# A change to a kernel

A Trainium2 kernel in Tile. Each change is traced through the code before it is run; then its result is given, and at the end why.

## The inputs

From the reference program:

~~~python
D_MODEL = 1024
BATCH = 1
SEQ = 1024
DEPTH = 1
CTX_LEN = 256
GRID_W = 64
RET_HEADS = 4
RET_DK = 128
RET_DV = 128
RET_QK = RET_HEADS * RET_DK
RET_V = RET_HEADS * RET_DV
DIFF_HEADS = 4
DIFF_HD = 64
DIFF_DV = 2 * DIFF_HD
DIFF_QK = DIFF_HEADS * 2 * DIFF_HD
DIFF_V = DIFF_HEADS * DIFF_DV
MIX_WIDTH = RET_V + DIFF_V
IN_COLS = 2 * RET_QK + 2 * RET_V + 2 * DIFF_QK + DIFF_V
D_FF = 2816
CONV_WIDTH = 3
CHUNK = 128
Q_BLOCK = 128
ROPE_BASE = 10000.0
EPS = 1e-6
GN_EPS = 1e-5
N_MOD = 6
kernel_name = "hybrid_retention_diffattn_dit_layer"
_drawn_inputs = setup_inputs
def setup_inputs(seed: int = 0) -> dict:
    key = jax.random.key(seed)
    ks = jax.random.split(key, 20)
    f32 = jnp.float32
    D = D_MODEL
    a = 5.0 + jnp.arange(RET_HEADS, dtype=f32)
    base_logit = jnp.log(2.0 ** a - 1.0)
    return {
        "x": jax.random.normal(ks[0], (BATCH, SEQ, D), f32),
        "c": jax.random.normal(ks[1], (BATCH, D), f32),
        "ctx": jax.random.normal(ks[2], (BATCH, CTX_LEN, D), f32),
        "c_ctx": jax.random.normal(ks[3], (D,), f32),
        "w_mod": jax.random.normal(ks[4], (DEPTH, D, N_MOD * D), f32) * (0.5 * D ** -0.5),
        "b_mod": jax.random.normal(ks[5], (DEPTH, N_MOD * D), f32) * 0.02,
        "norm1_g": 1.0 + 0.02 * jax.random.normal(ks[6], (DEPTH, D), f32),
        "w_in": jax.random.normal(ks[7], (DEPTH, D, IN_COLS), f32) * D ** -0.5,
        "ret_decay_logit": base_logit[None, None, :] + 0.1 * jax.random.normal(ks[8], (DEPTH, 2, RET_HEADS), f32),
        "ret_gn_g": 1.0 + 0.02 * jax.random.normal(ks[9], (DEPTH, 2, RET_V), f32),
        "diff_lambda": 0.1 * jax.random.normal(ks[10], (DEPTH, 4, DIFF_HD), f32),
        "diff_subln_g": 1.0 + 0.02 * jax.random.normal(ks[11], (DEPTH, DIFF_V), f32),
        "w_out": jax.random.normal(ks[12], (DEPTH, MIX_WIDTH, D), f32) * MIX_WIDTH ** -0.5,
        "norm2_g": 1.0 + 0.02 * jax.random.normal(ks[13], (DEPTH, D), f32),
        "w_up": jax.random.normal(ks[14], (DEPTH, D, 2 * D_FF), f32) * D ** -0.5,
        "conv_w": jax.random.normal(ks[15], (DEPTH, CONV_WIDTH, 2 * D_FF), f32) * CONV_WIDTH ** -0.5,
        "conv_b": 0.02 * jax.random.normal(ks[16], (DEPTH, 2 * D_FF), f32),
        "w_down": jax.random.normal(ks[17], (DEPTH, D_FF, D), f32) * D_FF ** -0.5,
        "final_g": 1.0 + 0.02 * jax.random.normal(ks[18], (D,), f32),
    }
def setup_inputs(seed=0):
    import zlib
    import numpy as np
    out = dict(_drawn_inputs(seed))
    spreads = {}
    factors = {'norm1_g': 6.214,
     'ret_gn_g': 8.0,
     'diff_lambda': 5.072,
     'diff_subln_g': 8.0,
     'norm2_g': 8.0,
     'conv_b': 8.0,
     'final_g': 2.903}
    for name, (base, spread) in spreads.items():
        noise = np.random.default_rng([zlib.crc32(name.encode()), seed]).standard_normal(out[name].shape)
        drawn = base * np.exp(spread * noise) if base else spread * noise
        out[name] = __import__('jax').numpy.asarray(drawn.astype(out[name].dtype))
    for name, factor in factors.items():
        out[name] = (out[name] * factor).astype(out[name].dtype)
    return out
~~~

## The kernel

This version passes the check below. Parts that the changes do not touch are left out, as marked.

~~~python
import itertools
from contextlib import ExitStack, nullcontext
import concourse.bass as bass
import concourse.tile as tile
from concourse import mybir
from concourse._compat import with_exitstack
F32 = mybir.dt.float32
F32R = mybir.dt.float32r
BF16 = mybir.dt.bfloat16
AF = mybir.ActivationFunctionType
ALU = mybir.AluOpType
AX = mybir.AxisListType
PSUM = bass.MemoryType.PSUM
DRAM = bass.MemoryType.DRAM
P = 128
D = 1024
KD = D // P
L = 1024
NT = L // P
# ... lines 20 to 23 left out
H = 4
DFF = 2816
NF = DFF // P
EPS = 1e-6
# ... lines 28 to 56 left out
OPS = dict(S="scores", M="least", E="exp", R="ratio", C="combine", T="turn", K="turned", V="values", O="out", Q="square", f="rstd", n="norm", Y="final", h="high", l="low")
TAU = dict(S0=0.6383, M0=1.1607, E0=1.3358, S1=0.0000, M1=0.2496, E1=0.5394, R=1.5264, C=1.9075, T0=2.7282, K0=2.9894, T1=2.0034, K1=2.3845, T2=2.5020, K2=2.8031, V0=3.2166, V1=3.3979, V2=3.4379, O=3.5960, Q=3.7453, f=4.1465, n=4.3243, Y=4.9985, h=5.1177, l=5.1770)
FORCE = (mybir.EngineType.PE, mybir.EngineType.DVE, mybir.EngineType.Activation, mybir.EngineType.SP)
def r32(ap):
    return ap.bitcast(F32)
@with_exitstack
def kernel_body(
# ... lines 64 to 74 left out
    w_out: bass.AP,
# ... lines 76 to 78 left out
):
    nc = tc.nc
    mm = nc.tensor.matmul
    kp = ctx.enter_context(tc.tile_pool(name="kp", bufs=1))
    edge = ctx.enter_context(tc.tile_pool(name="edge", bufs=1, side="right"))
    dr = ctx.enter_context(tc.tile_pool(name="dr", bufs=1, space=DRAM))
# ... lines 85 to 87 left out
        nc.vector.memset(pool.tile([P, n // 4], F32, name="pad", bufs=1), 0.0)
    pad(kp, 96)
    pad(edge, 224)
    ident = kp.tile([P, P], F32, name="ident")
    nc.sync.dma_start(out=ident, in_=consts[:, K_ID : K_ID + P])
    mhalf = kp.tile([P, 32], F32, name="mhalf")
    nc.vector.memset(mhalf, -0.5)
    ones = kp.tile([P, P], F32, name="ones")
# ... lines 96 to 102 stand in the diff
            if ins.engine not in engines:
                continue
            if ins.engine in last:
                tc.add_manual_dep(ins, last[ins.engine].name, mybir.DependencyInfo(mybir.DependencyClass.NoSync, mybir.DependencyReason.DATA), reason="order")
            last[ins.engine] = ins
    def passes(ps, lt, rt, first, last, more=False):
        lh, ll = lt
        rh, rl = rt
# ... lines 111 to 113 left out
    rqk_d = [dr.tile([P, NT, 4, P], F32, name=f"rqk{h}") for h in range(H)]
    kvg_d = [dr.tile([P, H, 4, 2, P], F32, name=f"kvg{g}") for g in range(NKT // 2)]
    ROW_KB, ROW_V, ROW_G, ROW_KF = 0, 1, 2, (3, 2)
    g1_d = dr.tile([P, D], F32, name="g1d")
    g2_d = dr.tile([P, D], F32, name="g2d")
    dq_d = [dr.tile([2, 64, 2, L], F32, name=f"dq{h}") for h in range(H)]
    dk_d = [dr.tile([2, 64, 2, LK], F32, name=f"dk{h}") for h in range(H)]
    dv_d = dr.tile([LK, 512], F32, name="dvd")
    x1_d = [dr.tile([P, D], F32, name=f"x1d{t}") for t in range(NT)]
    M = NF // 2
# ... lines 124 to 131 stand in the diff
    aload = ctx.enter_context(ExitStack())
    with ExitStack() as p1:
        pctx = p1.enter_context(ExitStack())
        late = p1.enter_context(ExitStack())
        wr = late.enter_context(tc.tile_pool(name="wr", bufs=2, side="right"))
        raws = ExitStack()
        xr = raws.enter_context(tc.tile_pool(name="xr", bufs=1, side="right"))
        hp = p1.enter_context(tc.tile_pool(name="hp", bufs=1))
        psl = p1.enter_context(ExitStack())
        psx = p1.enter_context(ExitStack())
        ps_a = psl.enter_context(tc.tile_pool(name="psa1", bufs=2, space=PSUM))
        pst = psx.enter_context(tc.tile_pool(name="pst1", bufs=3, space=PSUM))
        ps_b = psx.enter_context(tc.tile_pool(name="psb1", bufs=3, space=PSUM, side="right"))
        mm_tiles = [itertools.cycle([ps_a] * 2 + [ps_b] * 3)]
        def mm_tile(name):
            return next(mm_tiles[0]).tile([P, 512], F32, name=name, tag="mm")
# ... lines 148 to 158 left out
        n_slices = itertools.count()
        def slice_load(src):
            n = next(n_slices)
            raw = raw_pools[n % len(raw_pools)]().tile([P, 2, 512], F32, name="raw")
            nc.sync.dma_start(out=raw, in_=src)
            pool = slice_pools[n % len(slice_pools)]()
            whi = pool.tile([P, 2, 512], F32R, name="whi")
            wlo = pool.tile([P, 2, 512], F32R, name="wlo")
            return raw, whi, wlo
        def split_slice(raw, whi, wlo):
            nc.scalar.copy(whi, raw)
            nc.vector.tensor_tensor(out=wlo, in0=raw, in1=r32(whi), op=ALU.subtract)
        def stream_parts(b):
            sl = []
            def load():
                kk = len(sl)
                sl.append(slice_load(w_in[b][:, 2 * kk : 2 * kk + 2, :]))
                return sl[-1]
            def get(k, c0, c1):
                return tuple(t[:, k % 2, c0:c1] for t in sl[k // 2][1:])
            return get, load
        def stream_block(b):
            get, load = stream_parts(b)
            for _ in range(KD // 2):
                split_slice(*load())
# ... lines 184 to 192 left out
        def load_kvg(h, g, nm, r0, n, bufs=3):
# ... lines 194 to 200 left out
        def state_step(dst, prev, pu, h, d):
            if prev is None:
                nc.vector.tensor_copy(dst, pu)
            else:
                nc.vector.scalar_tensor_tensor(out=dst, in0=prev, scalar=cd[:, d * H + h : d * H + h + 1], in1=pu, op0=ALU.mult, op1=ALU.add)
# ... lines 206 to 212 left out
        class Step:
            def __init__(self, n):
# ... lines 215 to 217 left out
                qk = qks.pop(n)
# ... lines 219 to 222 left out
            def first_state(self):
# ... lines 224 to 228 left out
                for c in range(NTC):
                    dst = rt.tile([P, P], F32, name="Sf")
                    state_step(dst, prev, pu[:, c, :], self.h, 0)
                    prev = dst
# ... lines 233 to 238 left out
            def output(self):
# ... lines 240 to 249 left out
                rsqrt(self.ss, self.ss, 1.0, GN_EPS * P, 2)
# ... lines 251 to 255 left out
            def gate(self):
# ... lines 257 to 260 left out
                self.pool_ins = nc.gpsimd.tensor_tensor(out=self.y, in0=self.y, in1=self.sg, op=ALU.mult).ins
            def turn(self):
# ... lines 263 to 266 left out
                if self.t >= 4:
# ... lines 268 to 270 left out
                    if c == P:
                        nc.sync.dma_start(out=yr_d[1][:, self.h, o : o + 2 * P], in_=steps["out"][:, 0, :])
# ... lines 273 to 277 left out
                nc.vector.tensor_tensor(out=lo, in0=pt, in1=r32(hi), op=ALU.subtract)
                if c == P:
                    nc.sync.dma_start(out=yr_d[0][:, self.h, :, o : o + 2 * P], in_=r32(steps["out"]))
        steps, qks, kvgs = {}, {}, {}
        Sbs = []
        def states_before():
# ... lines 284 to 286 left out
            def ask():
                if pairs:
                    waiting.append(load_kvg(*pairs.pop(0), "b", ROW_KB, 2, bufs=5))
# ... lines 290 to 292 left out
        def states_after(seq, waiting, ask):
            kv = ahead = prev = Sb = None
            for h, c in seq + [(None, None)]:
                cur = ahead
                if c is not None:
                    if c % 2:
                        kv = waiting.pop(0)
                        ask()
                    ahead = h, c, kv[:, 0, c % 2, :], kv[:, 1, c % 2, :]
                if cur is not None:
# ... lines 303 to 305 left out
                    if cc == 1:
                        prev = None
                        Sb = sb.tile([P, NT, P], F32, name="Sb") if hc < H - 1 else rt.tile([P, NT, P], F32, name="Sb", bufs=1)
                        Sbs.append(Sb)
                    dst = rt.tile([P, P], F32, name="S0", tag="Sf") if cc == 1 else Sb[:, NT - 1 if cc == 0 else cc - 3, :]
                    state_step(dst, prev, pu, hc, 1)
                    prev = dst
                if c is not None:
                    yield
        def context_keys(h):
            steps["ctx"] = load_kvg(h, 0, "c", ROW_V, 2, 1)
        def outputs():
            n_steps = H * NT
            for n in range(-2, n_steps + 4):
# ... lines 320 to 325 left out
                yield
                if 0 <= n < n_steps:
                    steps[n].output()
                yield
# ... lines 330 to 337 left out
                yield
        side = {"g": iter(()), "rate": 0.0, "due": 0.0}
        def tick():
            side["due"] += side["rate"]
            while side["due"] >= 1.0:
                side["due"] -= 1.0
                next(side["g"], None)
# ... lines 345 to 355 left out
        def store_to(dst, func=AF.Copy, scale=1.0, c0=0, center=False):
            def fin(t, pt):
                st = ev.tile([P, 4, P], F32, name="st", bufs=3)
                nc.scalar.activation(st.rearrange("p h e -> p (h e)"), pt, func, scale=scale)
                if center:
# ... lines 361 to 363 left out
                    nc.vector.tensor_tensor(out=st, in0=st, in1=mu.unsqueeze(2).to_broadcast([P, 4, P]), op=ALU.subtract)
                nc.sync.dma_start(out=dst(c0 + t), in_=st)
# ... lines 366 to 376 left out
        def split_store(src, dst):
            n = src.shape[-1]
            hl = er.tile([P, 2, 512], F32R, name="xhl")
            nc.scalar.copy(hl[:, 0, :n], src)
            nc.vector.tensor_tensor(out=hl[:, 1, :n], in0=src, in1=r32(hl[:, 0, :n]), op=ALU.subtract)
            newest["sp"] = nc.sync.dma_start(out=dst.rearrange("m p a l -> (m p) a l"), in_=r32(hl[:, :, :n])).ins
        def rotated(pt, dst, rtab, blk, scale, col0, h, hf):
# ... lines 384 to 392 left out
            newest["dve"] = nc.vector.tensor_tensor(out=xa, in0=xa, in1=xb, op=ALU.add).ins
            c0 = col0 + hf * 512
            if blk == 32:
                split_store(xa, dst[h][:, :, :, c0 : c0 + 512])
            else:
                newest["sp"] = nc.sync.dma_start(out=dst[h][:, 4 * hf : 4 * hf + 4, :], in_=xa.rearrange("p (t l) -> p t l", l=P)).ins
# ... lines 399 to 408 left out
        def transposed(wget, dst, rtab, blk, scale, col0, order, nat=False, also=None):
# ... lines 410 to 456 left out
        def modulated2(i):
            acc = maccs.pop(i)
            if i in (0, 3):
                dst = g1_d if i == 0 else g2_d
# ... lines 461 to 479 left out
        with ExitStack() as p0:
            xp = p0.enter_context(tc.tile_pool(name="xp", bufs=1))
# ... lines 482 to 537 left out
            wget, load = stream_parts(2)
# ... lines 539 to 558 left out
            def second_half():
                rows = [xs[t] for t in range(4, 8)]
                for d in range(KD):
                    modulate(rows, d, 0, hT[0][1][:, d, :], hT[1][1][:, d, :])
                    yield
            def spare(n):
# ... lines 565 to 567 left out
            def context_rows():
                raws.close()
                cp = pctx.enter_context(tc.tile_pool(name="cp", bufs=1, side="right", reuse_waits="tile"))
                cT.extend(cp.tile([P, KD, LC], F32R, name=f"cT{a}") for a in range(2))
                for t, xt in enumerate(xc):
                    normalize(xt, t)
                    yield
                for d in range(KD):
                    modulate(xc, d, 1, cT[0][:, d, :], cT[1][:, d, :])
                    yield
# ... lines 578 to 582 left out
            raw, whi, wlo = load()
            for d in range(1, 4):
                weights(d)
            spare(SPARE[0])
# ... lines 587 to 609 left out
            nc.scalar.copy(whi[:, 0, :], raw[:, 0, :])
# ... lines 611 to 613 left out
            nc.scalar.copy(whi[:, 1, :], raw[:, 1, :])
            feature_high(0)
            nc.vector.tensor_tensor(out=wlo[:, 0, :], in0=raw[:, 0, :], in1=r32(whi[:, 0, :]), op=ALU.subtract)
# ... lines 617 to 619 left out
            spare(SPARE[1])
            for t in (2, 3):
                turned_to(t, 1, dve)
            nc.vector.tensor_tensor(out=wlo[:, 1, :], in0=raw[:, 1, :], in1=r32(whi[:, 1, :]), op=ALU.subtract)
            in_order(start)
            slices = {1: load()}
            for t in range(4, 8):
                row(t)
            part = [pool.tile([P, 512], F32, name="pn", tag="mm") for pool in (ps_a, ps_a, ps_b, ps_b)]
            xc, halves2, n_pinned = [], second_half(), None
            squared = {1: (None, 4, 5), 2: (6, None, None), 3: (7, None, None)}
            for d in range(KD):
                sq = squared.get(d, (None,) * 3)
                if d < KD - 1:
# ... lines 634 to 636 left out
                    if d in (0, 2):
                        slices[2 + d // 2] = load()
                    rw = row_out(d + 1)
                if d == 4:
                    n_pinned = len(nc.cur_bb.bb.instructions)
                    for t in range(NTC):
                        xc.append(xp.tile([P, D], F32, name=f"xc{t}"))
# ... lines 644 to 647 left out
                if d < KD - 1:
# ... lines 649 to 660 left out
                    if d in (0, 2, 4):
                        split_slice(*slices.pop(1 + d // 2))
                    for t in {2: (4, 5), 3: (6, 7)}.get(d, ()):
                        scaled1(xs[t], 2 + t)
                for t in range(1, 4):
                    value(d, t)
                    if d > 3 and t < 3:
                        next(halves2, None)
# ... lines 669 to 676 left out
        er = p1.enter_context(tc.tile_pool(name="er", bufs=2, reuse_waits="tile"))
        rp = p1.enter_context(tc.tile_pool(name="rp", bufs=1, reuse_waits="tile"))
        rc = late.enter_context(tc.tile_pool(name="rc", bufs=1, reuse_waits="tile"))
# ... lines 680 to 685 left out
        m2p = m2c.enter_context(tc.tile_pool(name="m2p", bufs=1, reuse_waits="tile"))
        raw_pools.append(lambda: m2p)
        slice_pools.append(lambda: m2p)
# ... lines 689 to 702 left out
        with tc.tile_pool(name="rc0", bufs=1) as r0:
# ... lines 704 to 707 left out
            for dst, c0, n in ((dec, K_REL, H * 2 * P), (qd, K_Q, H * 2 * P), (mk, K_M, 2 * P)):
                nc.sync.dma_start(out=dst, in_=consts[:, c0 : c0 + n].rearrange("p (h d l) -> p h d l", d=2, l=P) if dst is not mk else consts[:, c0 : c0 + n].rearrange("p (d l) -> p d l", d=2))
# ... lines 710 to 716 left out
            nc.vector.tensor_scalar(out=nlam, in0=ls[:, 1:2], scalar1=ls[:, 0:1], scalar2=LAMBDA_INIT, op0=ALU.subtract, op1=ALU.subtract)
# ... lines 718 to 752 left out
        raw_pools.pop()
        slice_pools.pop()
# ... lines 755 to 757 left out
        sb = rtx.enter_context(tc.tile_pool(name="sb", bufs=H - 1, side="right", reuse_waits="tile"))
        rt = rtx.enter_context(tc.tile_pool(name="rt", bufs=2, side="right", reuse_waits="tile"))
# ... lines 760 to 769 left out
        mm_tiles[0] = itertools.cycle([ps_a])
# ... lines 771 to 775 left out
        def loads(name, bufs=1, **kw):
            return aload.enter_context(tc.tile_pool(name=name, bufs=bufs, side="right", reuse_waits="tile", **kw))
        aq0, ak0, av, aq1, al = (loads(*args) for args in (("aq0",), ("ak0",), ("av", 2), ("aq1",), ("al", 2)))
        ak = [ak0]
        first_aT = ExitStack()
        at0 = first_aT.enter_context(tc.tile_pool(name="at0", bufs=2, side="right", reuse_waits="tile"))
        pss = {m: loads(f"pss{m}", space=PSUM) for m in (1, 0)}
        n_units = NT * H
        units = {}
        class Unit:
# ... lines 786 to 832 left out
            def rstd(self):
                nc.vector.scalar_tensor_tensor(out=self.ss, in0=self.e, scalar=EPS * P, in1=self.ss, op0=ALU.mult, op1=ALU.add)
                self.pool_ins = nc.gpsimd.tensor_tensor(out=self.ss, in0=self.ss, in1=mhalf[:, :1], op=ALU.pow)
            def norm(self):
                nc.scalar.activation(self.o, self.o, AF.Copy, scale=self.ss)
            def final(self):
                self.y = yraw("y12" if self.qt < 4 else "y22", self.h)[:, self.qt % 4 * P : (self.qt % 4 + 1) * P]
                self.py = psa.tile([P, P], F32, name="pty", tag="s", bufs=2)
                nc.tensor.transpose(self.py, self.o, ident)
            def high(self):
                nc.scalar.activation(self.y, self.py, AF.Copy, scale=self.gain)
            def low(self):
# ... lines 845 to 855 stand in the diff
        cur = {}
        def load(i):
            h, qt = divmod(i, NT)
            ms = ((1, 2), (0, 1)) if i == 0 else ((0, 2),)
            behind = iter(FIRST_LOADS if i == 0 else ())
            def spaced():
                n = next(behind, None)
                return nullcontext() if n is None else tc.issue_after(steps[n].pool_ins)
            if qt == 0:
                cur["k"] = ak[h % 2].tile([P, 2, LK], F32R, name="ks")
            if qt % 4 == 0:
                cur["q"] = (aq0, aq1)[qt // 4].tile([P, 2, 2, 4 * P], F32R, name="qhl")
            if qt % 4 == 0:
                for a in range(2):
                    with spaced():
                        nc.gpsimd.dma_start(out=cur["q"][a * 64 : (a + 1) * 64], in_=dq_d[h].rearrange("m p a l -> p a m l")[:, :, :, qt * P : (qt + 4) * P])
            if qt == 0:
                for m0, m1 in ms:
                    for a in range(2):
                        with spaced():
                            nc.gpsimd.dma_start(out=cur["k"][a * 64 : (a + 1) * 64, m0:m1], in_=dk_d[h].rearrange("m p a l -> p a m l")[:, a, m0:m1])
            if qt == 0:
                cur["v"] = av.tile([P, NKT, P], F32, name="va")
                nc.gpsimd.dma_start(out=cur["v"], in_=dv_d[:, h * P : (h + 1) * P].rearrange("(c p) e -> p c e", p=P))
            return dict(cur)
        warm = al.tile([P, 64], F32, name="warm", bufs=1)
        nc.scalar.activation(warm[:, 0:1], nlam, AF.Exp)
        fore = [load(i) for i in range(3)]
        for i in range(3):
            units[i] = Unit(i)
            vars(units[i]).update(fore[i])
        def begin(i, *todo):
            for op in todo:
                units[i].run(op)
                begun.add((i, op))
        class LastQueries:
# ... lines 892 to 912 left out
            def low(self):
                nc.vector.tensor_tensor(out=self.hl[:, 1, :], in0=self.xa, in1=r32(self.hl[:, 0, :]), op=ALU.subtract)
            def store(self):
                c0 = self.hf * 512
                nc.sync.dma_start(out=dq_d[self.h][:, :, :, c0 : c0 + 512].rearrange("m p a l -> (m p) a l"), in_=r32(self.hl))
            def copied(self):
                nc.scalar.activation(self.xa, self.pt, AF.Copy, scale=-DIFF_SCALE)
            def rotated_on_gpsimd(self):
# ... lines 921 to 924 left out
                for o, a, b, op in (
# ... lines 926 to 929 left out
                    (self.hl[:, 1, :], self.xa, r32(self.hl[:, 0, :]), ALU.subtract),
                ):
                    done.append(nc.gpsimd.tensor_tensor(out=o, in0=a, in1=b, op=op).ins)
# ... lines 933 to 943 left out
        begin(0, "R", "C")
# ... lines 945 to 956 left out
        qb.products(6, KD)
        qb.copied()
        begin(2, "E1", "S0")
        in_order(start, FORCE[:3])
        last_sum = qb.rotated_on_gpsimd()
        qb.store()
        psl.close()
    ctx_y = ctx.enter_context(ExitStack())
    opp = ctx_y.enter_context(tc.tile_pool(name="opp", bufs=1, reuse_waits="tile"))
    wrS = ExitStack()
    wrp = wrS.enter_context(tc.tile_pool(name="wrp", bufs=7, reuse_waits="tile"))
    def op_tile(tag, k, name=None):
        return opp.tile([P, 2, 512], F32R, name=name or f"op{tag}{k}", tag=f"{tag}{k}")
    def op_tiles(tag, name):
        return [op_tile(tag, k, f"{name}{k}") for k in range(4)]
    PLACES = dict(s2=0, s3=2, y12=4, y22=6)
    raw_tiles = {}
    def yraw(n, k):
        key = n, k // 2
        if key not in raw_tiles:
            raw_tiles[key] = opp.tile([P, 2, 512], F32, name=f"{n}{k // 2}", tag=f"r{PLACES[n] + k // 2}")
        return raw_tiles[key][:, k % 2, :]
# ... lines 979 to 984 stand in the diff
        def load(c):
            raws[c] = {}
            for n, half, k in (("w11", 0, c), ("w21", 0, 4 + c), ("w12", 1, c), ("w22", 1, 4 + c)):
                raws[c][n] = wrp.tile([P, 512], F32, name="woraw")
                nc.sync.dma_start(out=raws[c][n], in_=w_out[half][:, k, :])
        def op(o, a, b, f):
            nc.gpsimd.tensor_tensor(out=o, in0=a, in1=b, op=f)
        def split(o, raw, a, b, f):
            op(o[:, 0, :], a, b, f)
            yield
            op(raw, a, b, f)
# ... lines 996 to 1041 stand in the diff
        at = p2.enter_context(tc.tile_pool(name="at", bufs=2, reuse_waits="tile"))
        psa = p2.enter_context(tc.tile_pool(name="psa", bufs=1, space=PSUM, reuse_waits="tile"))
        start = len(nc.cur_bb.bb.instructions)
        order = sorted(TAU.items(), key=lambda it: it[1] % 1.0)
        for n in range(n_units + 8):
            if 2 < n < n_units:
                units[n] = Unit(n)
                vars(units[n]).update(fore[n])
            for op, t in order:
# ... lines 1051 to 1060 stand in the diff
            if n + 3 < n_units:
                with tc.issue_after(units[n - 5].pool_ins.ins) if n >= 5 else nullcontext():
                    fore.append(load(n + 3))
# ... lines 1064 to 1070 stand in the diff
    wst = ctx_r.enter_context(tc.tile_pool(name="wst", bufs=2, side="right"))
    wop = ctx_r.enter_context(tc.tile_pool(name="wop", bufs=6, side="right"))
    def split_op(src):
        hi = wop.tile([P, 4, P], F32R, name="whi")
        lo = wop.tile([P, 4, P], F32R, name="wlo")
        nc.scalar.copy(hi, src)
        nc.vector.tensor_tensor(out=lo, in0=src, in1=r32(hi), op=ALU.subtract)
        return hi, lo
    def raw_load(name, src, pool=None):
        o = (pool or wst).tile([P, KD, P], F32, name=name)
        nc.sync.dma_start(out=o, in_=src)
# ... lines 1082 to 1089 left out
    rwp = rawp.enter_context(tc.tile_pool(name="rwp", bufs=1, side="right"))
    x1lS = ExitStack()
    x1lp = x1lS.enter_context(tc.tile_pool(name="x1l", bufs=1, side="right"))
    xo = x1lS.enter_context(tc.tile_pool(name="xo", bufs=1, side="right"))
    x1 = [(x1lp if t < 4 else x1hp).tile([P, D], F32, name=f"x1_{t}") for t in range(NT)]
    raw0 = rwp.tile([P, KD, 512], F32, name="raw0")
    sm2 = rwp.tile([P, 64], F32, name="sm2")
    for t in range(NT):
        nc.sync.dma_start(out=x1[t], in_=x[t * P : (t + 1) * P, :])
    def norm2(t):
# ... lines 1100 to 1107 stand in the diff
            nc.tensor.transpose(pt[:, i * P : (i + 1) * P], x1[4 * hf + i][:, d * P : (d + 1) * P], ident)
        if on_act:
            nc.scalar.activation(raw, pt, AF.Identity, scale=m2[:, 1, d : d + 1], bias=m2[:, 0, d : d + 1])
        else:
            nc.vector.tensor_scalar(out=raw, in0=pt, scalar1=m2[:, 1, d : d + 1], scalar2=m2[:, 0, d : d + 1], op0=ALU.mult, op1=ALU.add)
    def split_to(src, tt, c):
        nc.scalar.copy(tt[c][:, 0, :], src)
        nc.vector.tensor_tensor(out=tt[c][:, 1, :], in0=src, in1=r32(tt[c][:, 0, :]), op=ALU.subtract)
    def turned0():
        for d in range(KD):
            turned(0, d, raw0[:, d, :], d % 2 == 0)
            split_to(raw0[:, d, :], (B11, B21)[d // 4], d % 4)
            yield
# ... lines 1121 to 1124 left out
    def sums_in_place(a, b):
        a1, a2, b1, b2 = a[:, 0:4, :], a[:, 4:8, :], b[:, 0:4, :], b[:, 4:8, :]
        nc.gpsimd.tensor_tensor(out=b1, in0=b1, in1=b2, op=ALU.add)
        nc.gpsimd.tensor_tensor(out=a1, in0=b1, in1=a1, op=ALU.subtract)
        nc.gpsimd.tensor_tensor(out=a2, in0=a2, in1=a1, op=ALU.subtract)
    C = 512
    left, right = slice(0, C), slice(C, D)
    with ExitStack() as p3:
        psr = p3.enter_context(tc.tile_pool(name="psr", bufs=1, space=PSUM, side="right", reuse_waits="tile"))
        pso = p3.enter_context(tc.tile_pool(name="pso", bufs=1, space=PSUM, reuse_waits="tile"))
        def others(name):
            return [(psr if r < 2 else pso).tile([P, C], F32, name=f"{name}{r}", tag=f"o{r}") for r in range(4)]
        def out_product(ps, r, y, w, first):
            rs = slice(r * P, (r + 1) * P)
            for k in range(4):
                passes(ps, (y[k][:, 0, rs], y[k][:, 1, rs]), (w[k][:, 0, :], w[k][:, 1, :]), first and k == 0, k == 3, not first)
                tick()
        def to_x1(t, cols, ps):
            nc.vector.tensor_tensor(out=x1[t][:, cols], in0=ps, in1=x1[t][:, cols], op=ALU.add)
        def split_into(o, src):
            nc.scalar.copy(o[:, 0, :], src)
            nc.vector.tensor_tensor(out=o[:, 1, :], in0=src, in1=r32(o[:, 0, :]), op=ALU.subtract)
        def c_ops(n):
            o = [wst.tile([P, 2, C], F32R, name=n, tag=("wra", "wrb")[k % 2]) for k in range(4)]
# ... lines 1149 to 1159 stand in the diff
                nc.sync.dma_start(out=o[k], in_=wt_d[n][k])
            return o
        def split_all(tag, name, srcs):
            o = op_tiles(tag, name)
# ... lines 1164 to 1176 stand in the diff
        other = others("os")
# ... lines 1178 to 1187 stand in the diff
        other = others("of")
        for r in range(4):
            out_product(other[r], r, s1o, t1o, True)
# ... lines 1191 to 1203 stand in the diff
        beside(turned0(), 0.5, -3.0)
        for r in range(4):
            out_product(chain[r], r, s3o, t3o, False)
            to_x1(4 + r, right, chain[r])
# ... lines 1208 to 1219 stand in the diff
    cmb = ctx_t.enter_context(tc.tile_pool(name="cmb", bufs=1, reuse_waits="tile"))
    psA = ctx_r.enter_context(tc.tile_pool(name="psA", bufs=4, space=PSUM, reuse_waits="tile"))
    psB = ctx_r.enter_context(tc.tile_pool(name="psB", bufs=2, space=PSUM, reuse_waits="tile"))
# ... lines 1223 to 1229 stand in the diff
        def less(o, a, b):
            nc.vector.tensor_tensor(out=o, in0=a, in1=b, op=ALU.subtract)
        for c in range(4):
            r12 = tmpT.tile([P, 512], F32, name="r12", bufs=2)
            turned(1, c, r12, True)
            b11 = raw0[:, c, :]
            less(b11, r12, b11)
            yield
            r22 = tmpT.tile([P, 512], F32, name="r22")
            turned(1, c + 4, r22, True)
            split_to(b11, T1, c)
            split_to(r22, B22, c)
            less(r12, r22, r12)
            less(b11, r22, b11)
            split_to(r12, T3, c)
            yield
        for c in range(4):
            b11, b21 = raw0[:, c, :], raw0[:, c + 4, :]
            split_to(b11, T2, c)
            less(b21, b21, b11)
            split_to(b21, T4, c)
            yield
    def bank(name, pool=None):
        return (next(bank_cycle) if pool is None else pool).tile([P, 512], F32, name=name, tag="bank")
    def first_sum(chain, second):
        ua = cmb.tile([P, L], F32, name="ua", bufs=2)
        nc.scalar.copy(ua[:, :512], chain)
        nc.vector.tensor_tensor(out=ua[:, :512], in0=second, in1=ua[:, :512], op=ALU.add)
        return ua
    def combined(j):
        a, b = raws.pop(0)
        a1, a2, b1, b2 = a[:, 0:4, :], a[:, 4:8, :], b[:, 0:4, :], b[:, 4:8, :]
        if j < NSUM:
            s3 = cmb.tile([P, 4, P], F32, name="cmb", bufs=3)
            nc.gpsimd.tensor_tensor(out=s3, in0=b2, in1=a1, op=ALU.subtract)
            return dict(p3=a2, p4=b2, p5=b1, p6=a1, p7=s3)
        s1, s2, s3 = [cmb.tile([P, 4, P], F32, name="cmb", bufs=3) for _ in range(3)]
        nc.gpsimd.tensor_tensor(out=s1, in0=b1, in1=b2, op=ALU.add)
        nc.gpsimd.tensor_tensor(out=s2, in0=s1, in1=a1, op=ALU.subtract)
        nc.gpsimd.tensor_tensor(out=s3, in0=a1, in1=b1, op=ALU.subtract)
        nc.gpsimd.tensor_tensor(out=b1, in0=a2, in1=s2, op=ALU.subtract)
        return dict(p1=a1, p2=a2, p3=b1, p4=b2, p5=s1, p6=s2, p7=s3)
    chain, second, first, fifth, third = {}, {}, {}, {}, {}
# ... lines 1273 to 1277 left out
    for j in range(NPRE):
        chain[j] = bank("chain", psA)
        product(chain[j], early[j][0], B11, True)
        second[j] = bank("second", psB)
        product(second[j], early[j][1], B21, True)
        if j < 2:
            split_ahead += [split_op(ops[i][("p5", "p3")[j]]) for i in range(NSUM)]
            first[j] = first_sum(chain[j], second[j])
    pstS.close()
    psC = ctx_r.enter_context(tc.tile_pool(name="psC", bufs=2, space=PSUM, side="right"))
    for j, pool in enumerate((psA, psC)):
        fifth[j] = bank("fifth", pool)
        product(fifth[j], split_ahead[j], T1, True)
    for j, pool in enumerate((psB, psC)):
        third[j] = bank("third", pool)
        product(third[j], split_ahead[NSUM + j], B22, True)
# ... lines 1294 to 1296 left out
    bank_cycle = itertools.cycle([psC] * 2 + [psB] * 2 + [psA] * 4)
    with ExitStack() as p4:
        up = p4.enter_context(tc.tile_pool(name="up", bufs=2, side="right", reuse_waits="tile"))
# ... lines 1300 to 1309 left out
        third_b = p4.enter_context(tc.tile_pool(name="third_b", bufs=1, side="right", reuse_waits="tile"))
        raws.append(up_load(NSUM))
        held = {}
        def down_operands(j, g):
# ... lines 1314 to 1317 left out
            if not odd:
                s34 = up.tile([P, 2, 512], F32, name="s34", bufs=1)
                nc.vector.tensor_tensor(out=s34[:, 0, :], in0=lo, in1=hi, op=ALU.subtract)
# ... lines 1321 to 1325 left out
            nc.vector.tensor_tensor(out=s21[:, 0, :], in0=s21[:, 1, :], in1=held["lo"], op=ALU.subtract)
            eng.dma_start(out=a_d[1][m], in_=s21)
            nc.vector.tensor_tensor(out=held["s34"][:, 1, :], in0=lo, in1=s21[:, 0, :], op=ALU.subtract)
            eng.dma_start(out=a_d[2][m], in_=held["s34"])
        class Block:
            def __init__(self, j):
# ... lines 1332 to 1334 left out
                if j < NPRE:
                    self.chain = chain[j]
                if j in first:
                    self.ua, self.third, self.fifth = first[j], third[j], fifth[j]
            def split(self, *ps):
                for p in ps:
                    self.halves[p] = split_op(self.ops[p])
            def op(self, p):
                if p not in self.halves:
                    self.split(p)
                return self.halves.pop(p)
            def begin(self):
                j = self.j
                if j >= NPRE:
                    self.chain, second[j] = bank("chain"), bank("second")
                    product(self.chain, self.op("p1"), B11, True)
                    product(second[j], self.op("p2"), B21, True)
                if j not in first:
                    self.ua = first_sum(self.chain, second[j])
                self.ub = up.tile([P, L], F32, name="ub")
            def sixth(self):
                product(self.chain, self.op("p6"), T2, False)
            def sixth_out(self):
                return nc.scalar.copy(self.ua[:, 512:], self.chain).ins
# ... lines 1359 to 1363 left out
            def fifth_new(self):
                self.third = self.fifth = bank("third")
                product(self.third, self.op("p5"), T1, True)
            def seventh(self):
                product(self.chain, self.op("p7"), T3, False)
            def seventh_out(self):
                nc.scalar.copy(self.ub[:, 512:], self.chain)
                nc.vector.tensor_tensor(out=self.ub[:, 512:], in0=self.fifth, in1=self.ub[:, 512:], op=ALU.add)
            def fourth(self):
                product(self.chain, self.op("p4"), T4, False)
            def fourth_out(self):
                nc.scalar.copy(self.ub[:, :512], self.chain)
            def middle(self, other):
                self.sixth()
                copied = self.sixth_out()
                if self.j == 3:
                    with tc.issue_after(copied):
                        other.left_middle()
                    other.left_sides()
                with tc.issue_after(copied) if self.j < 6 else nullcontext():
                    other.right_middle()
                    other.silu()
                other.right_sides()
                other.multiplied()
# ... lines 1388 to 1390 left out
            def end(self):
                product(self.third, self.op("p3"), B22, False)
# ... lines 1393 to 1411 left out
        raws.append(up_load(NSUM + 1))
# ... lines 1413 to 1416 left out
        b0.split("p6")
        b1.split("p6")
        b0.sixth()
        b0.split("p7", "p4")
# ... lines 1421 to 1423 left out
        b1.split("p7", "p4")
# ... lines 1425 to 1433 left out
        b2.ua = first_sum(b2.chain, second[2])
        b2.split("p6")
# ... lines 1436 to 1439 left out
        b2.split("p5", "p7")
        b3 = Block(3)
        b3.split("p1")
# ... lines 1443 to 1446 left out
        b3.split("p2")
# ... lines 1448 to 1461 left out
        for j in range(3, NF):
            if j + 1 < NF:
                raws.append(up_load(j + 1))
# ... lines 1465 to 1475 left out
        def split1(src):
            hi, lo = split_op(src.rearrange("p (a b) -> p a b", b=P))
# ... lines 1478 to 1483 left out
        for m in range(2):
            pa = flat(raw_load("wra", a_d[0][m].rearrange("p c (a b) -> p (c a) b", b=P)))
            pb = wst.tile([P, KD, P], F32, name="wrb")
            for r in range(2):
                nc.sync.dma_start(out=pb[:, 4 * r : 4 * r + 4, :], in_=w_down[2 * m + r][:, :C].rearrange("p (a b) -> p a b", b=P))
            pb = flat(pb)
            for i, cc in enumerate((c1, c2)):
                step(cc, split1(pa[:, i * C : (i + 1) * C]), split1(pb[:, i * C : (i + 1) * C]), m == 0, False)
# ... lines 1492 to 1498 left out
    with ExitStack() as p5:
        dop = p5.enter_context(tc.tile_pool(name="dop", bufs=2, side="right", reuse_waits="tile"))
        fin = p5.enter_context(tc.tile_pool(name="fin", bufs=1, side="right", reuse_waits="tile"))
        wres = p5.enter_context(tc.tile_pool(name="wres", bufs=1, reuse_waits="tile"))
        slots = itertools.cycle(("wra", "wrb"))
        def a_pair(i, m, n=2, alone=False):
            raw = raw_load(next(slots), a_d[i][m].rearrange("p c (a b) -> p (c a) b", b=P)) if n == 2 else wst.tile([P, KD, P], F32, name=next(slots))
            if n == 1:
                nc.sync.dma_start(out=raw[:, 0:4, :], in_=a_d[i][m][:, 0, :].rearrange("p (a b) -> p a b", b=P))
            raw = flat(raw)[:, : n * C]
            if alone:
                return [split1(raw[:, c * C : (c + 1) * C]) for c in range(n)]
# ... lines 1511 to 1520 left out
        W = {}
# ... lines 1522 to 1545 left out
        def add_to(pd, r, c):
            for t in range(4):
                dst = acc[4 * r + t][:, halves[c]]
# ... lines 1549 to 1553 left out
        def gated(t, c, src=None, xt=None):
            if xt is None:
                xt = x1_half(t, c)
            dst = acc[t][:, halves[c]]
# ... lines 1558 to 1568 left out
        def scaled(t, c0, c1_):
# ... lines 1570 to 1575 left out
        for m in range(M):
            s2, s1 = a_pair(1, m)
            t1 = split1(W[m, 0, 0])
# ... lines 1579 to 1590 left out
        for m in range(M):
            s3, s4 = a_pair(2, m)
# ... lines 1593 to 1609 left out
        def right_half(t, o):
            dst = acc[t][:, C:]
            nc.vector.tensor_tensor(out=dst, in0=o, in1=dst, op=ALU.add)
            squared(t, 1)
        def gained(r):
            dst = acc[r][:, C:]
# ... lines 1616 to 1703 left out
def kernel(**inputs):
# ... lines 1705 to 1708 left out
    args = [nc.dram_tensor(n, v.shape, mybir.dt.from_np(v.dtype), kind="ExternalInput").ap() for n, v in arrays.items()]
# ... lines 1710 to 1714 left out
~~~

## The check

Each version is built for the chip and then run in the instruction-level simulator with its race detector on. The run must end, and the outputs must be finite and agree with the reference within bounds. A version can fail by a data race, a semaphore race, a deadlock, NaN or inf, wrong values, a read of memory that it has not written, or a refusal by the build. The simulator fills memory that was never written with NaN and refuses most reads of bytes that still belong to an earlier tile. Tile gives a tile its slot at its first write; tiles of one tag take their slots in the order in which the code first writes them, while other ready work may be reordered; a deadlock over slots is found when the kernel is built.

## Change 1, to the kernel above

~~~diff
--- before.py
+++ after.py
@@ -96,7 +96,7 @@
     nc.vector.memset(ones, 1.0)
     def rsqrt(out_ap, in_ap, mul, eps, n):
         nc.vector.tensor_scalar(out=out_ap, in0=in_ap, scalar1=mul, scalar2=eps, op0=ALU.mult, op1=ALU.add)
-        nc.gpsimd.tensor_tensor(out=out_ap, in0=out_ap, in1=mhalf[:, :n], op=ALU.pow)
+        return nc.gpsimd.tensor_tensor(out=out_ap, in0=out_ap, in1=mhalf[:, :n], op=ALU.pow).ins
     def in_order(start, engines=FORCE, end=None):
         last = {}
         for ins in nc.cur_bb.bb.instructions[start:end]:
@@ -124,8 +124,7 @@
     a_d = [[dr.tile([P, 2, 512], F32, name=f"ad{i}_{m}") for m in range(M)] for i in range(3)]
     a_d.append([dr.tile([P, 2, 512], F32, name=f"ad3_{m}") for m in range((M + 1) // 2)])
     yr_d = [dr.tile([P, H, 2, 512], F32, name="yrd0"), dr.tile([P, H, 512], F32, name="yrd1")]
-    wb_d = {b: [dr.tile([P, 2, 512], F32, name=f"wbd{b}{c}") for c in range(4)] for b in ("t1", "w22")}
-    wt_d = {b: [dr.tile([P, 512], F32, name=f"wtd{b}{c}") for c in range(4)] for b in ("t3", "t4")}
+    wt_d = {b: [dr.tile([P, 512], F32, name=f"wtd{b}{c}") for c in range(4)] for b in ("t1", "t2", "t3", "t4")}
     m2 = kp.tile([P, 2, KD], F32, name="m2")
     nlam = kp.tile([P, 1], F32, name="nlam")
     subg = kp.tile([P, H], F32, name="subg")
@@ -845,11 +844,11 @@
                 if self.qt == 3:
                     opb[self.h] = op_tile("b", self.h)
                     nc.scalar.copy(opb[self.h][:, 0, :], yraw("y12", self.h))
-                    later.append((opb[self.h][:, 1, :], yraw("y12", self.h), r32(opb[self.h][:, 0, :]), ALU.subtract))
+                    later.append(dict(out=opb[self.h][:, 1, :], in0=yraw("y12", self.h), in1=r32(opb[self.h][:, 0, :]), op=ALU.subtract))
                 if self.qt == 7:
                     s2, y22, y12 = (yraw(n, self.h) for n in ("s2", "y22", "y12"))
-                    later.append((s2, y22, yraw("s3", self.h), ALU.subtract))
-                    later.append((y12, y12, s2, ALU.subtract))
+                    later.append(dict(out=s2, in0=y22, in1=yraw("s3", self.h), op=ALU.subtract))
+                    later.append(dict(out=y12, in0=y12, in1=s2, op=ALU.subtract))
             def run(self, op):
                 f, *g = op
                 getattr(self, OPS[f])(*(int(x) for x in g))
@@ -979,6 +978,12 @@
     opb, later = {}, []
     u_ops, v_ops, w_ops, a_ops = {}, {}, {}, {}
     def weight_blocks():
+        for k in range(4):
+            a_ops[k] = op_tile("a", k, "y11o")
+            nc.gpsimd.dma_start(out=a_ops[k], in_=yr_d[0][:, k])
+        for k in range(0, 4, 2):
+            yraw("s3", k)
+            nc.sync.dma_start(out=raw_tiles["s3", k // 2], in_=yr_d[1][:, k : k + 2])
         g1 = opp.tile([P, D], F32, name="g1", tag="r1")
         nc.sync.dma_start(out=g1, in_=g1_d)
         raws = {}
@@ -996,46 +1001,39 @@
             yield
             op(o[:, 1, :], raw, r32(o[:, 0, :]), ALU.subtract)
             yield
-        stages = itertools.cycle(range(4))
-        def staged(dst, *args):
-            o = op_tile("a", next(stages), "stage")
-            yield from split(o, *args)
-            nc.sync.dma_start(out=dst, in_=r32(o))
+        def kept(n, c, o, a, b):
+            op(o, a, b, ALU.subtract)
+            nc.sync.dma_start(out=wt_d[n][c], in_=o)
         load(0)
+        for k in range(4):
+            for a in range(2):
+                s3, part = yraw("s3", k), r32(a_ops[k][:, a, :])
+                op(s3, *((part, s3, ALU.subtract) if a == 0 else (s3, part, ALU.add)))
+                yield
         for c in range(4):
             if c < 3:
                 load(c + 1)
             w11, w21, w12, w22 = (raws[c][n] for n in ("w11", "w21", "w12", "w22"))
             ga, gb = g1[:, :512], g1[:, 512:]
-            u_ops[c], v_ops[c], w_ops[c] = (op_tile(t, c, n) for t, n in (("u", "w11o"), ("v", "w21o"), ("w", "t2o")))
+            u_ops[c], v_ops[c], w_ops[c] = (op_tile(t, c, n) for t, n in (("u", "w11o"), ("v", "w21o"), ("w", "w22o")))
             yield from split(u_ops[c], w11, w11, ga, ALU.mult)
             yield from split(v_ops[c], w21, w21, ga, ALU.mult)
             op(w12, w12, gb, ALU.mult)
             yield
-            yield from staged(wb_d["w22"][c], w22, w22, gb, ALU.mult)
-            yield from staged(wb_d["t1"][c], w11, w12, w11, ALU.subtract)
-            op(w12, w22, w12, ALU.subtract)
-            nc.sync.dma_start(out=wt_d["t3"][c], in_=w12)
+            yield from split(w_ops[c], w22, w22, gb, ALU.mult)
+            kept("t1", c, w11, w12, w11)
             yield
-            yield from split(w_ops[c], w22, w22, w11, ALU.subtract)
-            op(w21, w21, w22, ALU.subtract)
-            nc.sync.dma_start(out=wt_d["t4"][c], in_=w21)
+            kept("t3", c, w12, w22, w12)
             yield
-        for k in range(4):
-            a_ops[k] = op_tile("a", k, "y11o")
-            nc.gpsimd.dma_start(out=a_ops[k], in_=yr_d[0][:, k])
-        for k in range(0, 4, 2):
-            yraw("s3", k)
-            nc.sync.dma_start(out=raw_tiles["s3", k // 2], in_=yr_d[1][:, k : k + 2])
-        for k in range(4):
-            for a in range(2):
-                s3, part = yraw("s3", k), r32(a_ops[k][:, a, :])
-                op(s3, *((part, s3, ALU.subtract) if a == 0 else (s3, part, ALU.add)))
-                yield
-        while True:
-            if later:
-                op(*later.pop(0))
+            kept("t2", c, w22, w22, w11)
             yield
+            kept("t4", c, w21, w21, w22)
+            yield
+    def next_op():
+        if later:
+            nc.gpsimd.tensor_tensor(**later.pop(0))
+        else:
+            next(prep, None)
     prep = weight_blocks()
     with ExitStack() as p2:
         gap = p2.enter_context(tc.tile_pool(name="gap", bufs=1, reuse_waits="tile")).tile([P, GAP], F32, name="gap")
@@ -1051,10 +1049,10 @@
                 u = n - int(t)
                 if 0 <= u < n_units and (u, op) not in begun:
                     units[u].run(op)
-                if op == "f" and n >= 3:
-                    with tc.issue_after(units[u].pool_ins.ins) if 0 <= u < n_units else nullcontext():
+                if op == "f" and 5 <= n < n_units + 4:
+                    with tc.issue_after(units[u].pool_ins.ins):
                         for _ in range(3):
-                            next(prep)
+                            next_op()
             if n == 5:
                 first_aT.close()
                 ak.append(loads("ak1"))
@@ -1064,7 +1062,7 @@
         in_order(start)
         tc.add_manual_dep(last_sum, units[0].pool_ins.ins.name, mybir.DependencyInfo(mybir.DependencyClass.NoSync, mybir.DependencyReason.DATA), reason="order")
     while later:
-        next(prep)
+        next_op()
     aload.close()
     wrS.close()
     ctx_r = ctx.enter_context(ExitStack())
@@ -1100,8 +1098,9 @@
         nc.sync.dma_start(out=x1_d[t], in_=x1[t])
         sq = xo.tile([P, D], BF16, name="sq2")
         nc.scalar.activation(sq, x1[t], AF.Square, accum_out=sm2[:, t : t + 1])
-        rsqrt(sm2[:, t : t + 1], sm2[:, t : t + 1], 1.0 / D, EPS, 1)
+        power = rsqrt(sm2[:, t : t + 1], sm2[:, t : t + 1], 1.0 / D, EPS, 1)
         nc.vector.tensor_scalar(out=x1[t], in0=x1[t], scalar1=sm2[:, t : t + 1], scalar2=None, op0=ALU.mult)
+        return power
     def turned(hf, d, raw, on_act):
         pt = turn_tile[0]()
         for i in range(4):
@@ -1149,11 +1148,6 @@
             for k in range(4):
                 split_into(o[k], yraw(n, k))
             return o
-        def loaded(tag, src, name):
-            o = op_tiles(tag, name)
-            for k in range(4):
-                nc.gpsimd.dma_start(out=o[k], in_=src[k])
-            return o
         def raw_sums(n, tag):
             o = [wop.tile([P, C], F32, name=n, tag=tag) for _ in range(4)]
             for k in range(4):
@@ -1164,13 +1158,17 @@
             for k in range(4):
                 split_into(o[k], srcs[k])
             return o
-        spare = [psr.tile([P, C], F32, name="spare", tag=f"o{r}") for r in range(2)]
-        chain = [psr.tile([P, C], F32, name=f"oc{r}", tag=f"c{r}") for r in range(4)]
+        for r in range(2):
+            psr.tile([P, C], F32, name="spare", tag=f"o{r}")
+        chain = [psr.tile([P, C], F32, name=f"oc{r}", tag=f"c{r}") for r in (3, 0, 1, 2)]
+        chain = chain[1:] + chain[:1]
         for r in range(4):
             out_product(chain[r], r, a_ops, u_ops, True)
             to_x1(r, left, chain[r])
-        t1o = loaded("u", wb_d["t1"], "t1o")
+        t2raw = raw_sums("t2", "whi")
+        t1raw = raw_sums("t1", "wlo")
         s2o = c_ops("s2")
+        t2o = split_all("u", "t2o", t2raw)
         for k in range(4):
             for a in range(2):
                 nc.gpsimd.tensor_tensor(out=yraw("s2", k), in0=yraw("s2", k), in1=r32(a_ops[k][:, a, :]), op=ALU.add)
@@ -1178,10 +1176,10 @@
         for r in range(4):
             out_product(other[r], r, opb, v_ops, True)
             to_x1(r, left, other[r])
-        w22o = loaded("v", wb_d["w22"], "w22o")
+        t1o = split_all("v", "t1o", t1raw)
         s1o = split_all("a", "s1o", [yraw("s2", k) for k in range(4)])
         for r in range(4):
-            out_product(chain[r], r, s2o, w_ops, False)
+            out_product(chain[r], r, s2o, t2o, False)
             to_x1(r, right, chain[r])
         t3raw = raw_sums("t3", "whi")
         s4o = split_all("b", "s4o", [yraw("y12", k) for k in range(4)])
@@ -1191,13 +1189,13 @@
             to_x1(4 + r, right, other[r])
         t4raw = raw_sums("t4", "wlo")
         s3o = c_ops("s3")
-        t3o = split_all("w", "t3o", t3raw)
+        t3o = split_all("u", "t3o", t3raw)
         for r in range(4):
-            out_product(other[r], r, s4o, w22o, False)
+            out_product(other[r], r, s4o, w_ops, False)
             to_x1(r, right, other[r])
             norm2(r)
         y22o = split_all("a", "y22o", [yraw("y22", k) for k in range(4)])
-        t4o = split_all("u", "t4o", t4raw)
+        t4o = split_all("v", "t4o", t4raw)
         B11 = [op_tile("r", k, f"B11{k}") for k in range(4)]
         B21 = [op_tile("r", 4 + k, f"B21{k}") for k in range(4)]
         turn_tile = [lambda c=itertools.cycle(range(2)): psr.tile([P, 512], F32, name="pt3", tag=f"o{next(c)}")]
@@ -1208,12 +1206,13 @@
         pre = [raw_load("wra" if j < 2 else "wrb", w_up[j]) for j in range(NPRE)]
         early = [[split_op(a[:, c : c + 4, :]) for c in (0, 4)] for a in pre]
         raws = [up_load(j) for j in range(NSUM)]
-        for a, b in raws:
-            sums_in_place(a, b)
-        for r in range(4):
+        sums_in_place(*raws[0])
+        for r in (3, 0, 1, 2):
             out_product(chain[r], r, y22o, t4o, False)
             to_x1(4 + r, left, chain[r])
-            norm2(4 + r)
+            scaled = norm2(4 + r)
+        with tc.issue_after(scaled):
+            sums_in_place(*raws[1])
         beside(iter(()), 0.0)
     x1lS.close()
     ctx_t = ctx.enter_context(ExitStack())
@@ -1223,7 +1222,7 @@
     pstS = ExitStack()
     pst = pstS.enter_context(tc.tile_pool(name="pst3", bufs=2, space=PSUM, side="right", reuse_waits="tile"))
     turn_tile[0] = lambda: pst.tile([P, 512], F32, name="pt3", tag="tr")
-    T1, B22, T2, T3, T4 = (op_tiles(tag, n) for tag, n in (("b", "T1"), ("a", "B22"), ("v", "T2"), ("w", "T3"), ("u", "T4")))
+    T1, B22, T2, T3, T4 = (op_tiles(tag, n) for tag, n in (("b", "T1"), ("a", "B22"), ("u", "T2"), ("w", "T3"), ("v", "T4")))
     tmpS = ExitStack()
     tmpT = tmpS.enter_context(tc.tile_pool(name="tmpT", bufs=1, side="right"))
     def turned1():
~~~

### Trace

1. The hunks in order:
 - `rsqrt` returns the GpSimd instruction.
 - `wb_d` is dropped and `wt_d` gains `t1` and `t2`, [P, 512] F32 each.
 - `later` holds dicts.
 - `weight_blocks` loads `a_ops` (tags a0..a3) and `s3` (tags r2, r3) first; `w_ops` now holds w22; `staged` becomes `kept`, which stores a `wrp` tile directly.
 - `next_op` replaces the endless generator; the driving window is `5 <= n < n_units + 4`.
 - `norm2` returns its power instruction.
 - The out-projection loads t1 and t2 raw (tags wlo, whi) and splits them; tags u, v and w are reassigned; the chain order becomes 3, 0, 1, 2.
 - The second `sums_in_place` moves behind `scaled`.
 - T2, T3 and T4 take tags u, w and v.

2. `rsqrt`: `.ins` is taken from the returned handle, as `self.pool_ins = ...ins` does elsewhere. Callers that ignore the value are unaffected. Closed by the `return`.

3. Dicts in `later`: keys out, in0, in1, op match `nc.gpsimd.tensor_tensor(**later.pop(0))`. The operands are opp tiles in SBUF, so the rule that GpSimd cannot touch PSUM is kept.

4. The window: op "f" has TAU 4.1465, so u = n - 4. At n = 5, u = 1; at n = 20, u = 16; at n = 35, u = 31. All lie in 0..31, so removing the conditional is sound. Unit f is `rstd`, which sets `pool_ins` in the same trip.

5. Amount of work: the s3 loop yields 8. The window offers 31 × 3 = 93 calls, and `later` takes 4 × 3 = 12 in total, some perhaps after the window. All weights are therefore made. Exhaustion is harmless through `next(prep, None)`.

6. Tag r1 is shared by g1 and `s2` for heads 2 and 3. Does g1 still have readers when that s2 appears? Head 2, qt 7 is unit 23, and "l" at 5.1770 puts it at n = 28. Prep plus the first seven `later` ops make 71 calls, about 24 trips from n = 5, finished near n = 28, before that s2's first write in the next trip. g1's last reader precedes it.

7. Arithmetic: w11 becomes t1 = w12 - w11; w12 becomes t3 = w22 - w12; w22 becomes t2 = w22 - t1; w21 becomes t4 = w21 - t2. The removed code formed the same four differences. `split` leaves w22·gb in raw w22, so t1, t3 and t2 read scaled values. The values hold.

8. `wrp` has `bufs=7`, and all loads use name `woraw`, so they share 7 slots. Who holds the slots? `load(0)` writes w11, w21, w12, w22 of c = 0 (four). After the s3 loop, the c = 0 trip calls `load(1)`: w11, w21 and w12 of c = 1 take slots 5, 6 and 7. The eighth tile, w22 of c = 1, needs one release.

9. Which c = 0 tile can be released first? In the old code w11 was used by `split`, by `staged(t1)`, whose DMA read `o` (an "a" tile) and not w11, and by the t2 split. All of those are GpSimd operations, so w11 came free without help from SP.

10. In the new code `kept` runs `nc.sync.dma_start(out=wt_d[n][c], in_=o)` with o being the raw tile itself. The c = 0 accessors now include:
 - w11: the t1 store
 - w12: the t3 store
 - w22: the t2 store
 - w21: the t4 store
 
 Every one of the four tiles has a DMA store on `nc.sync` among its accessors. The three c = 1 tiles are needed later still, and each also has its own store.

11. Could the scheduler issue the t1 store before the eighth load? Code order is `load(c + 1)` first, then the ops and `kept`. The loop ends in `in_order(start)` with default `FORCE`, which lists `mybir.EngineType.SP`. That function walks every instruction from `start`, and for each engine adds a manual dependency on the preceding one. `start` is taken before the loop, and `prep` is first advanced inside it at n = 5, so these loads and stores are all in range. The SP chain is: s3 loads, g1, load(0) ×4, load(1) ×4, t1 store, t3 store, t2 store, t4 store.

12. Hence the cycle. The w22 load of c = 1 waits for a slot; any slot's release waits for a store from c = 0 (or a later one); each of those stores is chained after the w22 load on SP. No GpSimd progress breaks it, because GpSimd work alone releases none of the seven tiles. `issue_after` adds only edges and frees nothing.

13. Does another woraw slot exist, or another queue? `load` and `kept` both name `nc.sync`; no printed hunk changes `bufs=7`. The old t3 and t4 stores read w12 and w21, but there w11 was the one free of SP, which is why eight tiles over seven slots worked.

14. The remaining places, briefly. a_ops are loaded by `nc.gpsimd` from F32 into F32R; the Trainium skill places a cast to float32r on SWDGE, which is this queue. Tag a has no stage tiles now, so loading early displaces nothing.

15. Out-projection tags: u carries w11, then t2, t3 and T2; v carries w21, t1, t4 and T4; w carries w22 until the `s4o` product, then T3. Each refill follows, in code, the product that read the old operand. raw_sums t3 reuses whi (4 + 4 over 6 slots) after `split_all("u", "t2o", t2raw)` has read the first four. No fault appears.

16. Chain: tiles are created as 3, 0, 1, 2 and rotated by `chain[1:] + chain[:1]`, giving list positions 0, 1, 2, 3 with tags c0..c3. `scaled` is norm2(7)'s power after order 3, 0, 1, 2 (that is, `norm2(4 + 2)` last, unit 6); it is bound in either case.

17. Step 16 named 7 first and 6 afterwards: the last r is 2, so `scaled` is row 6. This does not alter the finding.

18. Weighing: the arithmetic, the tags and the window all hold. The slot cycle of step 12 does not depend on timing; it occurs on every schedule because the SP order is forced. It should be met when the kernel is built, as a deadlock over the `woraw` slots at the fourth load of c = 1.

Verdict before the run: it deadlocks (chance of passing: 5 in 100).

### Result

The version deadlocked.

~~~text
DeadlockException: Deadlock detected!
Tile woraw_5119 (needed by I-5120, InstDMACopy from kernel.py::994) is waiting for a slot of tag 'woraw' (without tag= or offset=, a tile's tag is its name) of pool 'wrp' (bufs=7); all of that tag's slots are held by woraw_4951, woraw_4953, woraw_4955, woraw_4957, woraw_5113, woraw_5115, woraw_5117.
Tile s21_6671 (needed by I-6738, InstTensorTensor from kernel.py::1034) is waiting for a slot of tag 'r1' of pool 'opp' (bufs=1); all of that tag's slots are held by g1_4949.
Tile y22o0_7525 (needed by I-7529, InstTensorCopy from kernel.py::1144) is waiting for a slot of tag 'a0' of pool 'opp' (bufs=1); all of that tag's slots are held by s1o0_7277.
Tile y22o1_7526 (needed by I-7531, InstTensorCopy from kernel.py::1144) is waiting for a slot of tag 'a1' of pool 'opp' (bufs=1); all of that tag's slots are held by s1o1_7278.
If the tiles on a line above must be live at the same time, raise bufs= for their tag or give some of them another tag.
  line 1710, in kernel: with tile.TileContext(nc) as tc:
~~~

## Trying a fix

Steps 8 to 12 found this. The message names `woraw_5119`, the fourth load of c = 1, waiting behind seven held slots of `wrp`: four from `load(0)`, three from `load(1)`. A repair must put a slot-freeing store before that load on SP; its lines on `r1`, `a0` and `a1` likely follow from it.

~~~diff
--- before.py
+++ after.py
@@ -988,7 +988,7 @@
         nc.sync.dma_start(out=g1, in_=g1_d)
         raws = {}
-        def load(c):
-            raws[c] = {}
-            for n, half, k in (("w11", 0, c), ("w21", 0, 4 + c), ("w12", 1, c), ("w22", 1, 4 + c)):
+        def load(c, part):
+            raws.setdefault(c, {})
+            for n, half, k in (("w11", 0, c), ("w21", 0, 4 + c), ("w12", 1, c), ("w22", 1, 4 + c))[part]:
                 raws[c][n] = wrp.tile([P, 512], F32, name="woraw")
                 nc.sync.dma_start(out=raws[c][n], in_=w_out[half][:, k, :])
@@ -1005,5 +1005,5 @@
             op(o, a, b, ALU.subtract)
             nc.sync.dma_start(out=wt_d[n][c], in_=o)
-        load(0)
+        load(0, slice(0, 4))
         for k in range(4):
             for a in range(2):
@@ -1013,5 +1013,5 @@
         for c in range(4):
             if c < 3:
-                load(c + 1)
+                load(c + 1, slice(0, 3))
             w11, w21, w12, w22 = (raws[c][n] for n in ("w11", "w21", "w12", "w22"))
             ga, gb = g1[:, :512], g1[:, 512:]
@@ -1025,4 +1025,6 @@
             yield
             kept("t3", c, w12, w22, w12)
+            if c < 3:
+                load(c + 1, slice(3, 4))
             yield
             kept("t2", c, w22, w22, w11)
~~~

The w22 load of c + 1 now follows the t3 store, the last use of w12 of c, so seven slots suffice. The next three loads need slots whose remaining stores, t2 and t4 among them, already stand before them on SP. No SBUF is added. The risk is that the lines on `r1`, `a0` and `a1` hide a second cycle in the out-projection; in printed code order g1 and s1o are read before their successors, so this looks small. Chance of passing: 84 in 100.

The patched version passed the check.

The pass confirms that moving the w22 load of c + 1 behind the t3 store breaks the cycle, and that the other three waits cleared with it; the patched version was not run on a chip. The patch cures the fault for the check and gives up part of the fourth load's lead. "A repair must put a slot-freeing store before that load on SP" is too strict: an eighth slot, if space allows, would also end the wait.

## Why change 1 failed

The deciding rule is Tile's: a slot comes free only after every access to its tile, a DMA store included, while `in_order(start)` chains SP instructions in code order through `FORCE`.

Before the change the slot count and load order were the same, but w11 and w22 were read only by GpSimd, through `staged`, `split` and `op`. Only w12 and w21 were stored directly, so two slots could come free without SP.

On a chip. The build stops while the instructions are being ordered, so no program exists and nothing reaches a chip.

The trace in hindsight. The trace's forecast was right, and steps 8 to 12 decided it.
Step 13 is false in "there w11 was the one free of SP". Old w22 was free too: its readers were `staged`, the w12 difference, the t2 split and the w21 difference, all GpSimd, so two tiles were free.
Step 16 is false in "`scaled` is norm2(7)'s power"; the last r is 2, so it is `norm2(6)`, as step 17 corrects.
The counts 14, 56, 64, 93 and 12 hold on recount. Step 6's freedom of r1 assumed that preparation advances, which the cycle prevented. The pass of the patched version shows no second fault behind it.

To carry over. When a change makes a DMA store read a rotating load tile directly, and the loads and stores share a queue kept in code order, list every access of each slot's holder and check that, for at least one holder, none has to wait, on that queue or through other waits, for the load that needs the slot. An access by another engine may stand after that load in the code, as the GpSimd reads of the old w11 did.
